# A change to a kernel

A Trainium2 kernel in raw Bass. Each change is traced through the code before it is run; then its result is given, and at the end why.

## The inputs

From the reference program:

~~~python
D_MODEL = 1024
BATCH = 1
SEQ = 512
DEPTH = 2
RMS_EPS = 1e-6
NEG_INF = -1e30
Q_BLOCK = 128
GLA_HEADS = 4
GLA_DK = 64
GLA_DV = 128
GLA_GATE_RANK = 16
GLA_TAU = 16.0
GLA_CHUNK = 64
DSA_HEADS = 4
DSA_HEAD_DIM = 64
IDX_HEADS = 8
IDX_DIM = 32
DSA_TOPK = 256
MLA_HEADS = 4
MLA_Q_RANK = 192
MLA_KV_RANK = 128
MLA_NOPE_DIM = 64
MLA_ROPE_DIM = 32
MLA_V_DIM = 64
MLA_QK_DIM = MLA_NOPE_DIM + MLA_ROPE_DIM
ROPE_THETA = 10000.0
D_FF = 4 * D_MODEL
GLA_WIDTH = GLA_HEADS * GLA_DV
DSA_WIDTH = DSA_HEADS * DSA_HEAD_DIM
MLA_WIDTH = MLA_HEADS * MLA_V_DIM
D_MIX = GLA_WIDTH + DSA_WIDTH + MLA_WIDTH
IN_SPLITS = (
    GLA_HEADS * GLA_DK,
    GLA_HEADS * GLA_DK,
    GLA_WIDTH,
    GLA_WIDTH,
    GLA_GATE_RANK,
    DSA_WIDTH,
    DSA_WIDTH,
    DSA_WIDTH,
    IDX_HEADS * IDX_DIM,
    IDX_DIM,
    IDX_HEADS,
    MLA_Q_RANK,
    MLA_KV_RANK,
    MLA_ROPE_DIM,
)
D_IN = sum(IN_SPLITS)
kernel_name = "hybrid_gla_dsa_mla_parallel_heads"
def setup_inputs(seed: int = 0) -> dict:
    key = jax.random.key(seed)
    ks = jax.random.split(key, 24)
    f32 = jnp.float32
    def dense(k, shape, fan_in, scale=1.0):
        return jax.random.normal(k, shape, f32) * (scale * fan_in ** -0.5)
    def gain(k, shape):
        return 1.0 + 0.02 * jax.random.normal(k, shape, f32)
    res_scale = (2 * DEPTH) ** -0.5
    return {
        "x": jax.random.normal(ks[0], (BATCH, SEQ, D_MODEL), f32),
        "attn_norm": gain(ks[1], (DEPTH, D_MODEL)),
        "w_in": dense(ks[2], (DEPTH, D_MODEL, D_IN), D_MODEL),
        "gla_gate_up": dense(ks[3], (DEPTH, GLA_GATE_RANK, GLA_HEADS * GLA_DK), GLA_GATE_RANK),
        "gla_gate_bias": 0.1 * jax.random.normal(ks[4], (DEPTH, GLA_HEADS * GLA_DK), f32),
        "gla_out_norm": gain(ks[5], (DEPTH, GLA_HEADS, GLA_DV)),
        "dsa_q_norm": gain(ks[6], (DEPTH, DSA_HEAD_DIM)),
        "dsa_k_norm": gain(ks[7], (DEPTH, DSA_HEAD_DIM)),
        "dsa_out_norm": gain(ks[8], (DEPTH, DSA_HEADS, DSA_HEAD_DIM)),
        "mla_q_latent_norm": gain(ks[9], (DEPTH, MLA_Q_RANK)),
        "mla_kv_latent_norm": gain(ks[10], (DEPTH, MLA_KV_RANK)),
        "mla_w_uq": dense(ks[11], (DEPTH, MLA_Q_RANK, MLA_HEADS * MLA_QK_DIM), MLA_Q_RANK),
        "mla_w_ukv": dense(ks[12], (DEPTH, MLA_KV_RANK, MLA_HEADS * (MLA_NOPE_DIM + MLA_V_DIM)), MLA_KV_RANK),
        "mla_q_norm": gain(ks[13], (DEPTH, MLA_QK_DIM)),
        "mla_k_norm": gain(ks[14], (DEPTH, MLA_QK_DIM)),
        "mla_out_norm": gain(ks[15], (DEPTH, MLA_HEADS, MLA_V_DIM)),
        "w_out": dense(ks[16], (DEPTH, D_MIX, D_MODEL), D_MIX, res_scale),
        "mlp_norm": gain(ks[17], (DEPTH, D_MODEL)),
        "w_up": dense(ks[18], (DEPTH, D_MODEL, D_FF), D_MODEL),
        "w_down": dense(ks[19], (DEPTH, D_FF, D_MODEL), D_FF, res_scale),
    }
def setup_inputs(seed=0):
    import zlib
    import numpy as np
    out = dict(_drawn_inputs(seed))
    spreads = {}
    factors = {'gla_gate_bias': 3.843,
     'gla_out_norm': 6.698,
     'dsa_q_norm': 6.673,
     'dsa_k_norm': 6.726,
     'dsa_out_norm': 6.32,
     'mla_q_latent_norm': 7.266,
     'mla_kv_latent_norm': 4.711,
     'mla_q_norm': 6.879,
     'mla_k_norm': 7.346,
     'mla_out_norm': 5.911,
     'mlp_norm': 3.119}
    for name, (base, spread) in spreads.items():
        noise = np.random.default_rng([zlib.crc32(name.encode()), seed]).standard_normal(out[name].shape)
        drawn = base * np.exp(spread * noise) if base else spread * noise
        out[name] = __import__('jax').numpy.asarray(drawn.astype(out[name].dtype))
    for name, factor in factors.items():
        out[name] = (out[name] * factor).astype(out[name].dtype)
    return out
~~~

## The kernel

This version passes the check below. Parts that the changes do not touch are left out, as marked.

~~~python
from contextlib import ExitStack
import numpy as np
import concourse.bass as bass
from concourse import mybir
F32 = mybir.dt.float32
F32R = mybir.dt.float32r
ALU = mybir.AluOpType
ACT = mybir.ActivationFunctionType
P = 128
T = 512
D = 1024
KB = D // P
TB = T // P
# ... lines 14 to 18 left out
GLA_H, GLA_DK, GLA_DV, RANK, TAU, CHUNK = 4, 64, 128, 16, 16.0, 64
H, DH = 4, 64
IDX_H, IDX_D = 8, 32
# ... lines 22 to 25 left out
QK = NOPE + ROPE
# ... lines 27 to 29 left out
GQ, GK, GV, GG, GLR, DQ, DK, DV, IQ, IK, IW, CQ, CKV, KR, D_IN = _C
UNITS = ["iq0", "iq1", "small", "dv", "dv", "dv", "cq", "ckv", "dq0", "dq1", "dk0", "dk1",
         "gq0", "gq1", "gk0", "gk1", "gg0", "gg1", "gg2", "gg3", "gv", "gv", "gv", "gv"]
# ... lines 33 to 39 left out
DVW = H * DH + IDX_H + RANK
DV_BLOCKS = [(0, 3), (3, 6), (6, 8)]
G_ATTN, G_MLP, G_BIAS, G_GLA, G_DQ, G_DK, G_DSA, G_QLAT, G_KVLAT, G_MQ, G_MK, G_MLA = (
# ... lines 43 to 59 left out
        self.sem = ctx.enter_context(nc.semaphore(name))
        self.per, self.start = per, start
    def at(self, layer, k):
        return self.sem, layer * self.per + (self.start + k + 1)
# ... lines 64 to 66 left out
USES = (
    [("iq0", 0), ("xstat", 6), ("iq1", 1), ("rcol", 7), ("small", 0),
     ("dv0", 4), ("dv1", 5), ("dv2", 6), ("dv3", 7), ("cq", 1), ("glr", 6)]
    + [(f"rel{i}", 2 + i % 2) for i in range(3 * IDX_H)]
    + [("ckv", 0), ("gz0", 4), ("gz1", 5), ("dq0", 1), ("cqst", 6), ("ckvst", 7)]
    + [("dq1", 0), ("dqst0", 2), ("mq0", 4), ("dk0", 1), ("mqst0", 6), ("mrot0", 7)]
    + [("dqst1", 3), ("mq1", 5), ("dk1", 0), ("mqst1", 6), ("mrot1", 7), ("dkst0", 2), ("mq2", 4)]
    + [("gq0", 1), ("mqst2", 6), ("mrot2", 7), ("dkst1", 3), ("mq3", 5)]
    + [("gq1", 0), ("mqst3", 6), ("mrot3", 7), ("krot", 2), ("mk0", 4)]
# ... lines 76 to 89 left out
class Banks:
# ... lines 91 to 101 left out
    def filled(self, l, name):
        b, _, k = self.place[name]
        return self.fill[b], l * self.fills[b] + (k + 1)
    def vacant(self, l, name):
        b, k, _ = self.place[name]
        return self.free[b], l * self.per[b] + (k + 1)
    def freed(self, l, name):
        b, k, _ = self.place[name]
        return self.free[b], l * self.per[b] + (k + 2)
    def on_fill(self, name):
        return self.fill[self.place[name][0]], 1
    def on_read(self, name):
        return self.free[self.place[name][0]], 1
NORMS = (["cqst", "ckvst", "dqst0", "mqst0", "dqst1", "mqst1", "dkst0", "mqst2", "dkst1", "mqst3"]
         + [f"mkst{h}" for h in range(H)] + [f"gst{h}" for h in range(GLA_H)]
# ... lines 117 to 123 stand in the diff
        slab = ctx.enter_context(nc.sbuf_tensor("slab", [P, 207 * 256], F32))
        del slab
        base = (base + 31) // 32 * 32
        cursor = [base]
        def place(name, shape, dt=F32, at=None):
            words = int(np.prod(shape[1:]))
            off = cursor[0] if at is None else at
            if at is None:
                cursor[0] += (4 * words + 31) // 32 * 32
                assert cursor[0] <= base + 207 * 1024, (name, cursor[0] - base)
            t = nc.alloc_sbuf_tensor_at(name, list(shape), dt, offset=off)
            return t, off
        x, _ = place("x", [P, KB, T])
        xgh, _ = place("xgh", [P, KB, T], F32R)
# ... lines 138 to 143 left out
        ke, ke0 = place("ke", [P, 2, TB, 256])
        gvt, _ = place("gvt", [P, TB, GLA_H * GLA_DV])
# ... lines 146 to 163 left out
        gg, _ = place("gg", [P, GLA_H, T])
        sel, _ = place("sel", [P, SEL_AT[4]])
        dvt, _ = place("dvt", [P, TB, DVW])
        pb, pb0 = place("pb", [P, 2, T])
# ... lines 168 to 173 left out
        tf, _ = place("tf", [P, 2, T])
# ... lines 175 to 178 left out
        ones, _ = place("ones", [P, P])
        rcol, _ = place("rcol", [P, TB])
# ... lines 181 to 193 left out
        def gain(c, lo=0, hi=P):
            return par[lo:hi, c:c + 1]
        B = Banks(ctx, nc)
        def S(name, per=1, start=0):
# ... lines 198 to 213 left out
        zeroed = S("zeroed", 6)
# ... lines 215 to 219 left out
        exp_ready = S("exp_ready", 2)
        nsq_ready = S("nsq_ready", N_NORM)
        nrs_ready = S("nrs_ready", N_NORM, start=1)
        nrs_used = S("nrs_used", N_NORM, start=2)
# ... lines 224 to 227 left out
        gexp_ready = S("gexp_ready", GLA_H)
# ... lines 229 to 244 left out
        act_chain = S("act_chain", ACT_LINKS)
        block = ctx.enter_context(nc.Block())
        def unit_done(l, u):
            if u >= N_IN:
                return B.filled(l, f"out{u - N_IN}")
            if UNITS[u] == "dv":
                return B.filled(l, "dv3") if u == 5 else token_spent.at(l, u - 3)
            if UNITS[u] == "gv":
                return B.filled(l, "gv3") if u == 23 else token_spent.at(l, u - 20 + 2)
            return B.filled(l, UNITS[u])
# ... lines 255 to 257 left out
        def norm_index(name):
            return NORMS.index(name)
# ... lines 260 to 274 left out
        def _(pool):
            pool.memset(ones[:], 1.0).then_inc(ones_ready.sem, 1)
            def sum_squares(l, half):
                for k in range(KB):
# ... lines 279 to 283 left out
                    else:
                        pool.wait_ge(*sq_summed.at(l, e - 1))
                        op = pool.tensor_tensor(lnb[:], lnb[:], sqb[:, k % 2], ALU.add)
                    op.then_inc(sq_summed.sem, 1)
            with pool.Fori(0, DEPTH) as l:
# ... lines 289 to 293 left out
                pool.memset(ikp[:], 0.0).then_inc(zeroed.sem, 1)
                pool.memset(dqp[:], 0.0).then_inc(zeroed.sem, 1)
                pool.memset(gqp[:], 0.0).then_inc(zeroed.sem, 1)
                pool.wait_ge(*lo_ready.at(l, POOL_LOW[0] + AHEAD - 1))
                for u in POOL_LOW:
# ... lines 299 to 301 left out
                    if u == 7:
                        pool.wait_ge(*B.filled(l, "rel23"))
                        alone(pool)
                        pool.memset(sct[:], 0.0).then_inc(zeroed.sem, 1)
                    if u == 19:
                        pool.wait_ge(*B.filled(l, "mv1"))
                        alone(pool)
                    if u in (19, 21):
                        pool.memset(ke[:, (u - 19) // 2], 0.0).then_inc(zeroed.sem, 1)
                sum_squares(l, 1)
                with pool.Fori(0, GROUPS) as g:
                    for d in range(KB):
                        pool.wait_ge(dn_freed[d % 2].sem, l * 16 + g * 4 + (d // 2 + 2))
                        pool.tensor_tensor(x[:, d], x[:, d], rsb[:, d % 2], ALU.add).then_inc(x_ready.sem, 1)
        @block.tensor
        def _(pe):
            def weights_ready(l, u):
                pe.wait_ge(*lo_ready.at(l, u))
            def n_block(k):
                return slice(k * P, (k + 1) * P)
# ... lines 322 to 336 left out
            def token_units(l, u0, blocks, width, stem):
                for i, (ka, kb) in enumerate(blocks):
# ... lines 339 to 341 left out
                    for tb in range(TB):
                        bank = B[f"{stem}{tb}"]
                        if i == 0:
                            pe.wait_ge(*B.vacant(l, f"{stem}{tb}"))
                        for k in range(ka, kb):
                            c = (k - ka) * width
                            r_h, r_l = wh[:, s, c:c + width], wl[:, s, c:c + width]
                            a_h = xgh[:, k, tb * P:(tb + 1) * P]
                            a_l = xgl[:, k, tb * P:(tb + 1) * P]
# ... lines 351 to 354 left out
                        if i == len(blocks) - 1 and tb < TB - 1:
                            m.then_inc(*B.on_fill(f"{stem}{tb}"))
# ... lines 357 to 360 left out
            def stat(l, name, lhsT, rhs, rows=P):
                pe.wait_ge(*nsq_ready.at(l, norm_index(name)))
                pe.wait_ge(*B.vacant(l, name))
                pe.matmul(B[name][0:rows, :], lhsT, rhs, start=True, stop=True).then_inc(*B.on_fill(name))
            def sq_of(name):
                return sqb[:, norm_index(name) % 2]
            pe.wait_ge(const_loaded, 16)
            pe.wait_ge(*ones_ready.at(0, 0))
            with pe.Fori(0, DEPTH) as l:
# ... lines 370 to 373 left out
                def total(name, half):
                    pe.wait_ge(*sq_summed.at(l, half * KB + KB - 1))
                    pe.wait_ge(*B.vacant(l, name))
                    pe.matmul(B[name][:], ones[:], lnb[:], start=True, stop=True).then_inc(*B.on_fill(name))
                def mla_q(h):
                    name = f"mq{h}"
                    pe.wait_ge(*nrs_used.at(l, 0))
# ... lines 381 to 386 left out
                def mla_q_rest(h):
                    stat(l, f"mqst{h}", ones[0:QK, 0:QK], sq_of(f"mqst{h}")[0:QK], QK)
# ... lines 389 to 391 left out
                    pe.matmul(B[f"mrot{h}"][64:QK], con[64:QK, C_ROT:C_ROT + ROPE], tf[64:QK, h % 2],
                              start=True, stop=True).then_inc(*B.on_fill(f"mrot{h}"))
                def mla_k(h):
                    name = f"mk{h}"
                    pe.wait_ge(*nrs_used.at(l, 1))
# ... lines 397 to 400 left out
                def mla_k_stat(h):
                    name = f"mkst{h}"
                    pe.wait_ge(*nsq_ready.at(l, norm_index(name)))
                    pe.wait_ge(*krsq_ready.at(l, 0))
                    pe.wait_ge(*B.vacant(l, name))
                    pe.matmul(B[name][0:QK], ones[0:NOPE, 0:QK], sq_of(name)[0:NOPE], start=True, stop=False)
                    pe.matmul(B[name][0:QK], ones[64:QK, 0:QK], cqn[64:QK, 1], start=False, stop=True)\
                        .then_inc(*B.on_fill(name))
                def mla_v(i):
                    name = f"mv{i}"
                    pe.wait_ge(*B.vacant(l, name))
                    vcols = par[:, W_UKV:N_PAR].rearrange("p (h c) -> p h c", h=H)[:, :, NOPE:NOPE + DH]
                    for j in range(2):
                        tb = 2 * i + j
                        m = pe.matmul(B[name][:, j * 256:(j + 1) * 256], ckvn[:, tb * P:(tb + 1) * P], vcols,
                                      start=True, stop=True)
                    m.then_inc(*B.on_fill(name))
                unit(0, before=x_part)
                total("xstat", 0)
                unit(1)
                pe.wait_ge(*rb_ready.at(l, 0))
                pe.wait_ge(*B.vacant(l, "rcol"))
                for tb in range(TB):
                    m = pe.transpose(B["rcol"][:, tb * P:(tb + 1) * P], rb[:, tb * P:(tb + 1) * P], ident)
                m.then_inc(*B.on_fill("rcol"))
                unit(2)
                token_units(l, 3, DV_BLOCKS, DVW, "dv")
                unit(6)
                pe.wait_ge(*B.freed(l, "dv3"))
                pe.wait_ge(*B.vacant(l, "glr"))
                for tb in range(TB):
                    m = pe.transpose(B["glr"][0:RANK, tb * P:(tb + 1) * P],
                                     dvt[:, tb, DVW - RANK:DVW], ident)
                m.then_inc(*B.on_fill("glr"))
                pe.wait_ge(*B.freed(l, "iq1"))
                pe.wait_ge(*ik_ready.at(l, 3))
                for i, (qb, h) in enumerate(REL):
                    pe.wait_ge(*B.vacant(l, f"rel{i}"))
                    n = (qb + 1) * P
                    pe.matmul(B[f"rel{i}"][:, 0:n], iqT[:, h // 4, qb * P:(qb + 1) * P], ikp[:, h % 4, 0:n],
                              start=True, stop=True).then_inc(*B.on_fill(f"rel{i}"))
                unit(7)
                pe.wait_ge(*B.freed(l, "glr"))
                for pr in range(2):
                    pe.wait_ge(*B.vacant(l, f"gz{pr}"))
# ... lines 446 to 448 left out
                pe.wait_ge(*nsq_ready.at(l, 0))
                pe.wait_ge(*B.vacant(l, "cqst"))
                pe.matmul(B["cqst"][:], ones[:], sqb[:, 0], start=True, stop=False)
                pe.matmul(B["cqst"][:], ones[0:64, :], lnb[0:64], start=False, stop=True)\
                    .then_inc(*B.on_fill("cqst"))
                stat(l, "ckvst", ones[:], sq_of("ckvst"))
# ... lines 455 to 491 left out
                for pr in range(2):
                    pe.wait_ge(*kend_ready.at(l, pr))
                    pe.wait_ge(*B.vacant(l, f"ketr{pr}"))
                    for tb in range(TB):
                        m = pe.transpose(B[f"ketr{pr}"][:, tb * P:(tb + 1) * P],
                                         tf[:, pr, tb * P:(tb + 1) * P], ident)
                    m.then_inc(*B.on_fill(f"ketr{pr}"))
                unit(19)
                token_units(l, 20, [(0, 2), (2, 4), (4, 6), (6, 8)], GLA_H * GLA_DV, "gv")
                for tb in range(TB):
                    pe.wait_ge(*B.freed(l, f"gv{tb}"))
                pe.wait_ge(*B.freed(l, "ketr1"))
                for pr in range(2):
                    for half in range(2):
                        name = f"inc{pr}{half}"
                        pe.wait_ge(*B.vacant(l, name))
                        for c in range(4 * half, min(4 * half + 4, NCHUNK - 1)):
                            for hp in range(2):
                                h = 2 * pr + hp
                                m = pe.matmul(B[name][hp * 64:(hp + 1) * 64, (c % 4) * P:(c % 4 + 1) * P],
                                              ke[:, c % 2, c // 2, h * GLA_DK:(h + 1) * GLA_DK],
                                              gvt[:, c // 2, h * GLA_DV:(h + 1) * GLA_DV], start=True, stop=True)
                        m.then_inc(*B.on_fill(name))
                pe.wait_ge(*B.freed(l, "gq1"))
                pe.wait_ge(*B.freed(l, "gk1"))
                def gla_scores(h):
                    pe.wait_ge(*B.vacant(l, f"gs{h}"))
                    for tb in range(TB):
                        tk = slice(tb * P, (tb + 1) * P)
                        m = pe.matmul(B[f"gs{h}"][:, tk], kinv[:, h // 2, tk], gqp[:, h, tk], start=True, stop=True)
                    m.then_inc(*B.on_fill(f"gs{h}"))
                def gla_out(h):
                    name = f"go{h}"
                    pe.wait_ge(*B.vacant(l, name))
                    pe.wait_ge(*B.freed(l, f"gs{h}"))
                    if h == 0:
                        pe.wait_ge(*B.freed(l, "inc11"))
                    for tb in range(TB):
                        pe.matmul(B[name][:, tb * P:(tb + 1) * P], gvt[:, tb, h * GLA_DV:(h + 1) * GLA_DV],
                                  sct[:, h % 2, tb], start=True, stop=False)
                        for c in (2 * tb, 2 * tb + 1):
# ... lines 533 to 540 left out
                for h in range(GLA_H):
# ... lines 542 to 544 left out
                    if h >= 1:
                        stat(l, f"gst{h - 1}", ones[:], sq_of(f"gst{h - 1}"))
                stat(l, "gst3", ones[:], sq_of("gst3"))
# ... lines 548 to 566 left out
                def weigh(j):
# ... lines 568 to 572 left out
                    pe.wait_ge(*B.freed(l, f"pt{j}"))
                    v = vm if j < H * TB else dvt
# ... lines 575 to 579 left out
                pe.wait_ge(*nrs_used.at(l, norm_index("mkst3")))
                pe.wait_ge(*B.freed(l, "mv1"))
# ... lines 582 to 599 left out
                def mlp_unit(s, waits, src_h, src_l, filled, before=None):
# ... lines 601 to 608 left out
                    m.then_inc(filled.sem, 1)
# ... lines 610 to 633 left out
                pe.wait_ge(*B.freed(l, "out6"))
# ... lines 635 to 643 left out
        def _(act):
# ... lines 645 to 647 left out
            def split(s, loads):
                act.wait_ge(raw_loaded[s], 16 * loads)
                act.activation(wh[:, s], raw[:, s], ACT.Copy).then_inc(hi_ready.sem, 1)
# ... lines 651 to 653 left out
            with act.Fori(0, DEPTH) as l:
                links = [0]
                def link(ins):
                    links[0] += 1
                    ins.then_inc(act_chain.sem, 1)
                    act.wait_ge(*act_chain.at(l, links[0] - 1))
                def next_unit(u):
                    act.wait_ge(*unit_done(l, u))
                    split(u % 2, l * (N_UNIT // 2) + ((u + AHEAD) // 2 + 1))
                def gained(k, e, dst, g):
                    act.activation(dst[:, k], x[:, k], ACT.Copy, scale=gain(g + k)).then_inc(xh_ready.sem, 1)
                    if e >= 2:
                        act.wait_ge(*sq_summed.at(l, e - 2))
                    act.activation(sqb[:, k % 2], x[:, k], ACT.Square).then_inc(sq_ready.sem, 1)
                def square(name, src, rows=slice(0, P), wait=None):
# ... lines 669 to 674 stand in the diff
                    act.wait_ge(*nrs_ready.at(l, i - 1))
                    act.activation(lnb[0:rows], B[name][0:rows, :], ACT.Ln, scale=1.0 / n, bias=eps[0:rows])\
                        .then_inc(*B.on_read(name))
                    act.wait_ge(*B.freed(l, name))
                    act.wait_ge(*nrs_used.at(l, i - 2))
                    act.activation(rsb[0:rows, i % 2], lnb[0:rows], ACT.Exp, scale=-0.5).then_inc(nrs_ready.sem, 1)
                act.wait_ge(par_loaded, 16 * l + 16)
                for k in range(KB):
                    act.wait_ge(*x_ready.at(l, k - KB))
                    gained(k, k, xgh, G_ATTN)
                def tasks(u):
                    if u == 0:
                        act.wait_ge(*B.filled(l, "xstat"))
                        act.activation(rb[:], B["xstat"][:], ACT.Ln, scale=1.0 / D, bias=eps)\
                            .then_inc(*B.on_read("xstat"))
                        act.wait_ge(*B.freed(l, "xstat"))
                        act.activation(rb[:], rb[:], ACT.Exp, scale=-0.5).then_inc(rb_ready.sem, 1)
                    if u == 2:
                        act.wait_ge(*ik_ready.at(l, 0))
                        for j in (0, 1, 3):
                            act.activation(ikp[32 * j:32 * j + 32, j], ikp[64:96, 2], ACT.Copy)\
# ... lines 696 to 698 left out
                    if u == 6:
                        act.wait_ge(*B.filled(l, "glr"))
                        act.activation(glrs[:], B["glr"][0:RANK, :], ACT.Copy).then_inc(*B.on_read("glr"))
                        for i, (qb, h) in enumerate(REL):
                            n = (qb + 1) * P
                            act.wait_ge(*B.filled(l, f"rel{i}"))
                            if i >= 2:
                                act.wait_ge(*rel_used.at(l, i - 2))
                            act.activation(sqb[:, i % 2, 0:n], B[f"rel{i}"][:, 0:n], ACT.Relu)\
                                .then_inc(*B.on_read(f"rel{i}"))
                    if u == 7:
                        for pr in range(2):
                            act.wait_ge(*B.filled(l, f"gz{pr}"))
                            bias = gain(G_BIAS + pr)
                            act.activation(tf[:, pr], B[f"gz{pr}"][:], ACT.Identity, bias=bias)
                            act.activation(e2[:, pr], B[f"gz{pr}"][:], ACT.Abs, bias=bias)\
                                .then_inc(*B.on_read(f"gz{pr}"))
                            act.wait_ge(*B.freed(l, f"gz{pr}"))
                            link(act.activation(e2[:, pr], e2[:, pr], ACT.Exp, scale=-1.0))
                            act.activation(e2[:, pr], e2[:, pr], ACT.Ln, bias=ones[:, 0:1])\
                                .then_inc(gate_ready.sem, 1)
                        act.wait_ge(*rel_used.at(l, 3 * IDX_H - 1))
                        act.wait_ge(*B.freed(l, "cq"))
                        act.activation(lnb[0:64], cqn[0:64, 1], ACT.Square)
                        square("cqst", cqn[:, 0])
                        square("ckvst", ckvn[:], wait=B.freed(l, "ckv"))
                    if u == 8:
                        for pr in range(2):
                            act.wait_ge(*decay_ready.at(l, pr))
                            act.activation(e1[:, pr], tf[:, pr], ACT.Exp, scale=1.0 / TAU)
                            act.activation(e2[:, pr], tf[:, pr], ACT.Exp, scale=-1.0 / TAU)\
                                .then_inc(exp_ready.sem, 1)
                        factor("cqst", Q_RANK)
# ... lines 732 to 753 stand in the diff
                        square("mkst0", B["mk0"][0:NOPE, :], slice(0, NOPE), wait=B.filled(l, "mk0"))
                    if 14 <= u <= 17:
                        if u < 17:
                            h = u - 13
                            square(f"mkst{h}", B[f"mk{h}"][0:NOPE, :], slice(0, NOPE), wait=B.filled(l, f"mk{h}"))
                        factor(f"mkst{u - 14}", QK, QK)
                    if u in (17, 18):
                        i = u - 17
                        act.wait_ge(*B.filled(l, f"mv{i}"))
                        act.activation(vm[:, 2 * i:2 * i + 2], B[f"mv{i}"][:].rearrange("p (t c) -> p t c", t=2), ACT.Copy)\
                            .then_inc(*B.on_read(f"mv{i}"))
                    if 16 <= u <= 19:
                        h = u - 16
                        act.wait_ge(*B.freed(l, f"gg{h}"))
                        if h == 0:
# ... lines 769 to 775 stand in the diff
                def mix_high(j, k):
                    act.wait_ge(*mixf_ready.at(l, j))
                    act.activation(xgh[:, k], tf[:, j % 2], ACT.Copy).then_inc(mixh_ready.sem, 1)
                for h in range(GLA_H):
                    square(f"gst{h}", B[f"go{h}"][:], wait=B.filled(l, f"go{h}"))
                    if h >= 1:
                        factor(f"gst{h - 1}", GLA_DV)
                        mix_high(h - 1, h - 1)
                factor("gst3", GLA_DV)
                mix_high(3, 3)
                def exponentials(j):
                    n = (j % TB + 1) * P
                    scale = (QK if j < H * TB else DH) ** -0.5
                    act.wait_ge(*lg_ready.at(l, j))
                    act.activation(pba[:, j % PLANES, 0:n], pba[:, j % PLANES, 0:n], ACT.Exp, scale=scale,
                                   bias=nb[:, j:j + 1], accum_out=rsum[:, j:j + 1]).then_inc(p_ready.sem, 1)
                def turned(j):
                    n = (j % TB + 1) * P
                    act.wait_ge(*B.filled(l, f"pt{j}"))
                    if j >= PLANES:
                        act.wait_ge(*weighed.at(l, j - PLANES))
                    act.activation(ptba[:, j % PLANES, 0:n], B[f"pt{j}"][:, 0:n], ACT.Copy)\
                        .then_inc(*B.on_read(f"pt{j}"))
                def out_square(b):
                    square(f"aost{b}", B[f"ao{b}"][:], wait=weighed.at(l, PAIR * (b + 1) - 1))
# ... lines 801 to 815 left out
                for d in range(KB):
                    next_unit(N_IN + d)
                    act.wait_ge(*B.freed(l, f"out{d}"))
                    gained(d, KB + d, xmh, G_MLP)
                with act.Fori(0, GROUPS) as g:
                    with act.Fori(0, 4) as p:
                        for s in range(2):
                            act.wait_ge(up_filled[s].sem, l * 16 + g * 4 + p + 1)
                            act.wait_ge(hl_ready.sem, l * 32 + g * 8 + p * 2 + (s + 1))
                            act.activation(tf[:, s], B.t[s][:], ACT.Relu).then_inc(up_freed[s].sem, 1)
                            act.wait_ge(up_freed[s].sem, l * 16 + g * 4 + p + 2)
                            act.activation(hh[:, p * 2 + s], tf[:, s], ACT.Square).then_inc(hh_ready.sem, 1)
# ... lines 828 to 833 left out
        def _(vec):
            for sem in (lo_ready, xl_ready, nrs_ready, nrs_used, weighed, hl_ready, *up_freed, *dn_freed):
                vec.sem_inc(sem.sem, sem.start)
            for freed in B.free:
                vec.sem_inc(freed, 1)
# ... lines 839 to 846 left out
            with vec.Fori(0, DEPTH) as l:
                links = [0]
                def link(ins):
                    links[0] += 1
                    ins.then_inc(vec_chain.sem, 1)
                    vec.wait_ge(*vec_chain.at(l, links[0] - 1))
# ... lines 853 to 855 left out
                def gained_low(k, e, dst_h, dst_l, g):
                    vec.wait_ge(*xh_ready.at(l, e))
                    vec.scalar_tensor_tensor(dst_l[:, k], x[:, k], gain(g + k), dst_h[:, k],
                                             ALU.mult, ALU.subtract).then_inc(xl_ready.sem, 1)
                def evacuate(name, dst, rows=slice(0, P), factor=None):
                    vec.wait_ge(*B.filled(l, name))
                    f = rb[rows] if factor is None else factor
                    vec.tensor_tensor(dst, B[name][rows, :], f, ALU.mult).then_inc(*B.on_read(name))
                def select_step(i):
# ... lines 865 to 867 left out
                    link(vec.max(top, scores_of(qb)))
                    alone(vec)
                    link(vec.match_replace(scores_of(qb), top, scores_of(qb), TAKEN))
                def use_factor(name):
                    vec.wait_ge(*nrs_ready.at(l, norm_index(name)))
                    return rsb[:, norm_index(name) % 2]
                vec.wait_ge(par_loaded, 16 * l + 16)
                for k in range(KB):
                    gained_low(k, k, xgh, xgl, G_ATTN)
                vec.wait_ge(*rb_ready.at(l, 0))
                def dsa_queries(pr):
                    f = use_factor(f"dqst{pr}")
                    if pr == 0:
                        vec.wait_ge(*zeroed.at(l, 1))
                    for hp in range(2):
                        r = slice(64 * hp, 64 * hp + 64)
                        op = vec.scalar_tensor_tensor(dqp[r, 2 * pr + hp], dqr[r, pr], gain(G_DQ, r.start, r.stop),
                                                      f[r], ALU.mult, ALU.mult)
                    op.then_inc(nrs_used.sem, 1)
                def dsa_keys(pr):
                    f = use_factor(f"dkst{pr}")
# ... lines 889 to 899 stand in the diff
                    vec.wait_ge(*B.filled(l, f"mrot{h}"))
                    vec.wait_ge(*qg_ready.at(l, h))
                    after(vec.tensor_tensor(tf[64:QK, h % 2], B[f"mrot{h}"][64:QK, :], sin, ALU.mult),
                          B.on_read(f"mrot{h}")[0], B.freed(l, f"mrot{h}")[1])
                    link(vec.tensor_tensor(tf[64:QK, h % 2], tf[64:QK, h % 2], qT[64:QK, h], ALU.add))
                    f = use_factor(f"mqst{h}")
                    after(vec.tensor_tensor(qT[0:QK, h], tf[0:QK, h % 2], f[0:QK], ALU.mult),
                          nrs_used.sem, nrs_used.at(l, norm_index(f"mqst{h}"))[1])
                def mla_keys(h):
                    f = use_factor(f"mkst{h}")
                    vec.scalar_tensor_tensor(kT[0:NOPE, h], B[f"mk{h}"][0:NOPE, :], gain(G_MK, 0, NOPE), f[0:NOPE],
                                             ALU.mult, ALU.mult).then_inc(*B.on_read(f"mk{h}"))
# ... lines 912 to 918 stand in the diff
                    if u == 0:
                        evacuate("iq0", iqT[:, 0])
                    if u == 1:
                        evacuate("iq1", iqT[:, 1])
                    if u == 2:
                        vec.wait_ge(*B.filled(l, "small"))
                        link(vec.tensor_tensor(cqn[0:64, 1], B["small"][0:64, :], rb[0:64], ALU.mult))
                        vec.wait_ge(*zeroed.at(l, 0))
                        vec.tensor_tensor(ikp[64:96, 2], B["small"][64:96, :], rb[64:96], ALU.mult)\
                            .then_inc(ik_ready.sem, 1)
                        vec.tensor_tensor(kT[64:QK, 0], B["small"][96:P, :], rb[96:P], ALU.mult)\
                            .then_inc(*B.on_read("small"))
                        vec.wait_ge(*B.freed(l, "small"))
                        vec.tensor_scalar(kT[64:QK, 2], kT[64:QK, 0], gain(G_MK, 64, QK), None, ALU.mult)\
                            .then_inc(kr_ready.sem, 1)
                        vec.wait_ge(*kr_ready.at(l, 0))
                        vec.tensor_tensor(kT[64:QK, 3], kT[64:QK, 2], cos, ALU.mult).then_inc(krg_ready.sem, 1)
                        vec.wait_ge(*B.filled(l, "rcol"))
                        vec.tensor_copy(rcol[:].unsqueeze(2),
                                        B["rcol"][:].rearrange("p (t c) -> p t c", t=TB)[:, :, 0:1])\
# ... lines 939 to 945 stand in the diff
                        vec.wait_ge(*B.freed(l, "dv1"))
                        vec.wait_ge(*B.freed(l, "dv2"))
                        vec.wait_ge(*B.freed(l, "dv3"))
                        link(vec.tensor_scalar(iws[:], dvt[:, 1:4, H * DH:H * DH + IDX_H],
                                               float(IDX_H * IDX_D) ** -0.5, None, ALU.mult))
                    if u == 6:
                        evacuate("cq", cqn[:, 0])
                        for i, (qb, h) in enumerate(REL):
                            n = (qb + 1) * P
                            dst = scores_of(qb)
                            vec.wait_ge(*B.freed(l, f"rel{i}"))
                            after(vec.scalar_tensor_tensor(dst, sqb[:, i % 2, 0:n], iws[:, qb - 1, h:h + 1],
                                                           causal(qb) if h == 0 else dst, ALU.mult, ALU.add),
                                  rel_used.sem, rel_used.at(l, i)[1])
                    if u == 7:
                        evacuate("ckv", ckvn[:])
                        for pr in range(2):
                            vec.wait_ge(*gate_ready.at(l, pr))
                            link(vec.scalar_tensor_tensor(e1[:, pr], tf[:, pr], 0.0, e2[:, pr],
                                                          ALU.min, ALU.subtract))
                            vec.tensor_tensor_scan(tf[:, pr], con[:, C_SCAN:C_SCAN + T], e1[:, pr], 0.0,
                                                   ALU.mult, ALU.add).then_inc(decay_ready.sem, 1)
                    if u in (8, 9):
                        evacuate(f"dq{u - 8}", dqr[:, u - 8])
                    if u == 8:
                        f = use_factor("cqst")
                        vec.scalar_tensor_tensor(cqn[:, 0], cqn[:, 0], gain(G_QLAT), f, ALU.mult, ALU.mult)
                        vec.scalar_tensor_tensor(cqn[0:64, 1], cqn[0:64, 1], gain(G_QLAT + 1, 0, 64), f[0:64],
                                                 ALU.mult, ALU.mult).then_inc(nrs_used.sem, 1)
                        f = use_factor("ckvst")
                        vec.scalar_tensor_tensor(ckvn[:], ckvn[:], gain(G_KVLAT), f, ALU.mult, ALU.mult)\
                            .then_inc(nrs_used.sem, 1)
# ... lines 978 to 990 left out
                    if u in (12, 13):
                        pr = u - 12
                        vec.wait_ge(*exp_ready.at(l, pr))
                        vec.wait_ge(*zeroed.at(l, 2))
                        link(vec.scalar_tensor_tensor(kinv[:, pr], rb[:], GLA_DK ** -0.5, e1[:, pr],
                                                      ALU.mult, ALU.mult))
                        vec.wait_ge(*B.filled(l, f"gq{pr}"))
                        vec.tensor_tensor(gqp[0:64, 2 * pr], B[f"gq{pr}"][0:64, :], kinv[0:64, pr], ALU.mult)
                        vec.tensor_tensor(gqp[64:P, 2 * pr + 1], B[f"gq{pr}"][64:P, :], kinv[64:P, pr], ALU.mult)\
                            .then_inc(*B.on_read(f"gq{pr}"))
# ... lines 1001 to 1004 left out
                    if u == 13:
                        mla_queries(3)
                        vec.wait_ge(*B.filled(l, "krot"))
                        vec.wait_ge(*krg_ready.at(l, 0))
                        after(vec.tensor_tensor(kT[64:QK, 0], B["krot"][64:QK, :], sin, ALU.mult),
                              B.on_read("krot")[0], B.freed(l, "krot")[1])
                        link(vec.tensor_tensor(kT[64:QK, 3], kT[64:QK, 3], kT[64:QK, 0], ALU.add))
                    if u in (14, 15):
                        pr = u - 14
                        link(vec.tensor_tensor(e2[:, pr], e2[:, pr], rb[:], ALU.mult))
                        vec.wait_ge(*B.filled(l, f"gk{pr}"))
                        vec.tensor_tensor(kinv[:, pr], B[f"gk{pr}"][:], e2[:, pr], ALU.mult)\
                            .then_inc(*B.on_read(f"gk{pr}"))
                        vec.wait_ge(*B.freed(l, f"gk{pr}"))
                        dec = e1[:, pr].rearrange("p (c t) -> p c t", t=CHUNK)[:, :, CHUNK - 1:CHUNK]
                        vec.tensor_tensor(tf[:, pr].rearrange("p (c t) -> p c t", t=CHUNK),
                                          kinv[:, pr].rearrange("p (c t) -> p c t", t=CHUNK),
                                          dec.to_broadcast([P, NCHUNK, CHUNK]), ALU.mult)\
                            .then_inc(kend_ready.sem, 1)
                    if 14 <= u <= 17:
                        mla_keys(u - 14)
                    if 16 <= u <= 19:
# ... lines 1027 to 1042 stand in the diff
                steps = 3 * (TOPK // 8)
                per_slot = {u: 4 for u in range(7, 19)}
                done = 0
                for u in range(N_IN):
                    if u not in POOL_LOW:
                        low_part(u % 2, hi_ready.at(l, u + AHEAD))
                    tasks(u)
                    for i in range(done, done + per_slot.get(u, 0)):
                        select_step(i)
                    done += per_slot.get(u, 0)
                assert done == steps
                for qb in (1, 2, 3):
                    link(vec.tensor_scalar(scores_of(qb), scores_of(qb), TAKEN * 0.5, NEG, ALU.is_gt, ALU.mult))
                vec.wait_ge(*zeroed.at(l, 3))
                for pr in range(2):
                    for c in range(NCHUNK - 1):
                        name = f"inc{pr}{c // 4}"
                        inc = B[name][:, (c % 4) * P:(c % 4 + 1) * P]
                        if c % 4 == 0:
                            vec.wait_ge(*B.filled(l, name))
# ... lines 1063 to 1065 left out
                        else:
                            op = vec.scalar_tensor_tensor(st[:, c + 1, pr], st[:, c, pr],
                                                          e1[:, pr, c * CHUNK + CHUNK - 1:c * CHUNK + CHUNK], inc,
                                                          ALU.mult, ALU.add)
                        if last:
                            op.then_inc(*B.on_read(name))
                            vec.wait_ge(*B.freed(l, name))
                        else:
                            link(op)
                def masked_scores(h):
                    vec.wait_ge(*B.filled(l, f"gs{h}"))
                    if h >= 2:
                        vec.wait_ge(*B.filled(l, f"go{h - 2}"))
                    src = B[f"gs{h}"][:].rearrange("p (t c) -> p t c", t=TB)
                    for hp in range(2):
                        r = slice(64 * hp, 64 * hp + 64)
                        m = con[r, C_GM:C_GM + CHUNK].unsqueeze(1).to_broadcast([64, TB, CHUNK])
                        op = vec.tensor_tensor(sct[r, h % 2, :, r], src[r, :, r], m, ALU.mult)
                    op.then_inc(*B.on_read(f"gs{h}"))
                def mix(j, name, bank, g, gate=None):
                    f = use_factor(name)
                    op = vec.scalar_tensor_tensor(tf[:, j % 2], B[bank][:], gain(g), f, ALU.mult, ALU.mult)
                    op.then_inc(*B.on_read(bank))
                    vec.wait_ge(*B.freed(l, bank))
                    if gate is None:
                        vec.sem_inc(mixf_ready.sem, 1)
                    else:
                        vec.tensor_tensor(tf[:, j % 2], tf[:, j % 2], gg[:, gate], ALU.mult)\
                            .then_inc(mixf_ready.sem, 1)
                    vec.sem_inc(nrs_used.sem, 1)
                def mix_low(j):
                    vec.wait_ge(*mixh_ready.at(l, j))
                    vec.tensor_tensor(xgl[:, MIXED[j]], tf[:, j % 2], xgh[:, MIXED[j]], ALU.subtract)\
# ... lines 1099 to 1106 left out
                def mask_max(j):
                    qb = j % TB
                    n = (qb + 1) * P
                    scale = (QK if j < H * TB else DH) ** -0.5
                    mask = scores_of(qb) if j >= H * TB and qb >= 1 else causal(qb)
                    vec.wait_ge(*B.filled(l, f"lg{j}"))
                    if j >= PLANES:
                        vec.wait_ge(*B.filled(l, f"pt{j - PLANES}"))
                    alone(vec)
                    vec.tensor_tensor_reduce(pba[:, j % PLANES, 0:n], B[f"lg{j}"][:, 0:n], mask, 1.0, -3.4e38,
                                             ALU.add, ALU.max, mx[:, j:j + 1]).then_inc(*B.on_read(f"lg{j}"))
                    vec.wait_ge(*B.freed(l, f"lg{j}"))
                    vec.tensor_scalar(nb[:, j:j + 1], mx[:, j:j + 1], -scale, None, ALU.mult)\
                        .then_inc(lg_ready.sem, 1)
                def normalise(j):
                    n = (j % TB + 1) * P
                    vec.wait_ge(*p_ready.at(l, j))
                    link(vec.reciprocal(rinv[:, j:j + 1], rsum[:, j:j + 1]))
# ... lines 1125 to 1143 left out
                for d in range(KB):
                    low_part(d % 2, hi_ready.at(l, N_IN + d + AHEAD))
                    vec.wait_ge(*B.filled(l, f"out{d}"))
                    vec.tensor_tensor(x[:, d], x[:, d], B[f"out{d}"][:], ALU.add).then_inc(*B.on_read(f"out{d}"))
                    gained_low(d, KB + d, xmh, xml, G_MLP)
                def hidden_group(g):
                    with vec.Fori(0, 4) as p:
                        for s in range(2):
                            vec.wait_ge(hh_ready.sem, l * 32 + g * 8 + p * 2 + (s + 1))
                            vec.tensor_tensor(sqb[:, s], tf[:, s], tf[:, s], ALU.mult).then_inc(hid_ready.sem, 1)
# ... lines 1154 to 1167 left out
                vec.wait_ge(*B.filled(l, "mstat"))
                vec.tensor_scalar(rb[:], B["mstat"][:], 1.0 / D, EPS, ALU.mult, ALU.add).then_inc(*B.on_read("mstat"))
                vec.wait_ge(*B.freed(l, "mstat"))
# ... lines 1171 to 1179 left out
def weight_stream(w_in, w_out, w_up, w_down):
    cols = {"iq": IQ, "dq": DQ, "dk": DK, "gq": GQ, "gk": GK, "gg": GG}
# ... lines 1182 to 1185 left out
    for l in range(DEPTH):
        n = l * N_UNIT
        token = 0
        for u, name in enumerate(UNITS):
# ... lines 1190 to 1196 left out
            elif name == "dv":
                a, b = DV_BLOCKS[u - 3]
                rows, c = (a * P, b * P), np.r_[DV:DV + H * DH, IW:IW + IDX_H, GLR:GLR + RANK]
            elif name == "gv":
                rows, c = (2 * (u - 20) * P, 2 * (u - 19) * P), np.r_[GV:GV + GLA_H * GLA_DV]
            else:
                c0 = cols[name[:2]] + P * int(name[2:])
# ... lines 1204 to 1216 left out
def parameter_blocks(a):
    par = np.zeros((DEPTH, P, N_PAR), a["attn_norm"].dtype)
    for l in range(DEPTH):
# ... lines 1220 to 1230 left out
        q[0:QK, G_MQ] = a["mla_q_norm"][l]
# ... lines 1232 to 1274 left out
~~~

## The check

Each version is built for the chip and then run in the instruction-level simulator with its race detector on. The run must end, and the outputs must be finite and agree with the reference within bounds. A version can fail by a data race, a semaphore race, a deadlock, NaN or inf, wrong values, a read of memory that it has not written, or a refusal by the build. The simulator fills memory that was never written with NaN and refuses most reads of bytes that still belong to an earlier tile. The race detector takes semaphore waits and drains, with what follows from them, as order. Queue order serves between TensorE's matmuls and transposes, except in the row-tile case below; on another engine it does not order a compute instruction's write after an earlier compute instruction's read, whatever the distance. It also counts as data races, when nothing orders them, two engines on one PSUM bank and 32-partition quadrant, reads included; two matmuls from different row tiles of one tiling mode into one bank and quadrant; and two Pool instructions in which different Q7 cores both read or both write the same 16 partitions, the cores being counted from each operand's start partition. A wait on an engine's compute instruction covers its earlier compute instructions. Most reads of SBUF or PSUM bytes last written under another tensor's name are refused, padding included.

## Change 1, to the kernel above

~~~diff
--- before.py
+++ after.py
@@ -117,7 +117,7 @@
          + [f"aost{b}" for b in range(4)])
 N_NORM = len(NORMS)
 VEC_LINKS = 400
-ACT_LINKS = 2
+ACT_LINKS = 6
 def build_trunk(nc, x_in, stream, params, consts, out):
     with ExitStack() as ctx:
         base = nc.sbuf_base if isinstance(nc.sbuf_base, int) else nc.sbuf_base()
@@ -669,6 +669,14 @@
                     if wait is not None:
                         act.wait_ge(*wait)
                     act.activation(sqb[rows, norm_index(name) % 2], src, ACT.Square).then_inc(nsq_ready.sem, 1)
+                def query_square(h):
+                    square(f"mqst{h}", B[f"mq{h}"][0:QK, :], slice(0, QK), wait=B.filled(l, f"mq{h}"))
+                    if h == 0:
+                        act.wait_ge(*exp_ready.at(l, 1))
+                    if h >= 2:
+                        act.wait_ge(*nrs_used.at(l, norm_index(f"mqst{h - 2}")))
+                    act.activation(tf[0:QK, h % 2], B[f"mq{h}"][0:QK, :], ACT.Copy, scale=gain(G_MQ, 0, QK))\
+                        .then_inc(*B.on_read(f"mq{h}"))
                 def factor(name, n, rows=P):
                     i = norm_index(name)
                     act.wait_ge(*B.filled(l, name))
@@ -732,22 +740,22 @@
                         factor("ckvst", KV_RANK)
                         square("dqst0", dqr[:, 0], wait=B.freed(l, "dq0"))
                     if u == 9:
-                        square("mqst0", B["mq0"][0:QK, :], slice(0, QK), wait=B.filled(l, "mq0"))
+                        query_square(0)
                         factor("dqst0", DH)
                         square("dqst1", dqr[:, 1], wait=B.freed(l, "dq1"))
                     if u == 10:
                         factor("mqst0", QK, QK)
-                        square("mqst1", B["mq1"][0:QK, :], slice(0, QK), wait=B.filled(l, "mq1"))
+                        query_square(1)
                         factor("dqst1", DH)
                         square("dkst0", dkn[:, 0], wait=B.freed(l, "dk0"))
                     if u == 11:
                         factor("mqst1", QK, QK)
-                        square("mqst2", B["mq2"][0:QK, :], slice(0, QK), wait=B.filled(l, "mq2"))
+                        query_square(2)
                         factor("dkst0", DH)
                         square("dkst1", dkn[:, 1], wait=B.freed(l, "dk1"))
                     if u == 12:
                         factor("mqst2", QK, QK)
-                        square("mqst3", B["mq3"][0:QK, :], slice(0, QK), wait=B.filled(l, "mq3"))
+                        query_square(3)
                         factor("dkst1", DH)
                     if u == 13:
                         factor("mqst3", QK, QK)
@@ -769,7 +777,28 @@
                             act.wait_ge(*nrs_used.at(l, norm_index("dqst1")))
                         if h >= 2:
                             act.wait_ge(*gg_ready.at(l, h - 2))
-                        act.activation(pb[:, h % 2], gg[:, h], ACT.Exp, scale=-1.0).then_inc(gexp_ready.sem, 1)
+                        link(act.activation(pb[:, h % 2], gg[:, h], ACT.Exp, scale=-1.0))
+                        act.activation(pb[:, h % 2], pb[:, h % 2], ACT.Identity, bias=ones[:, 0:1])\
+                            .then_inc(gexp_ready.sem, 1)
+                    if u == 5:
+                        for tb in range(2):
+                            act.wait_ge(*B.filled(l, f"dv{tb}"))
+                            act.wait_ge(*B.freed(l, "rcol"))
+                            act.activation(dvt[:, tb], B[f"dv{tb}"][:, 0:DVW], ACT.Copy, scale=rcol[:, tb:tb + 1])\
+                                .then_inc(*B.on_read(f"dv{tb}"))
+                    if u == 22:
+                        act.wait_ge(*zeroed.at(l, 5))
+                        for pr in range(2):
+                            act.wait_ge(*B.filled(l, f"ketr{pr}"))
+                            src = B[f"ketr{pr}"][:].rearrange("p (t c) -> p t c", t=TB)
+                            cols = slice(pr * P, (pr + 1) * P)
+                            act.activation(ke[0:64, 0, :, cols], src[0:64], ACT.Copy)
+                            act.activation(ke[64:P, 1, :, cols], src[64:P], ACT.Copy).then_inc(*B.on_read(f"ketr{pr}"))
+                    if u == 23:
+                        for tb in range(2):
+                            act.wait_ge(*B.filled(l, f"gv{tb}"))
+                            act.activation(gvt[:, tb], B[f"gv{tb}"][:], ACT.Copy, scale=rcol[:, tb:tb + 1])\
+                                .then_inc(*B.on_read(f"gv{tb}"))
                 for u in range(N_IN):
                     next_unit(u)
                     tasks(u)
@@ -889,11 +918,6 @@
                     vec.scalar_tensor_tensor(dkn[:, pr], dkn[:, pr], gain(G_DK), f, ALU.mult, ALU.mult)\
                         .then_inc(nrs_used.sem, 1)
                 def mla_gain(h):
-                    if h == 0:
-                        vec.wait_ge(*exp_ready.at(l, 1))
-                    vec.wait_ge(*nsq_ready.at(l, norm_index(f"mqst{h}")))
-                    vec.tensor_scalar(tf[0:QK, h % 2], B[f"mq{h}"][0:QK, :], gain(G_MQ, 0, QK), None, ALU.mult)\
-                        .then_inc(*B.on_read(f"mq{h}"))
                     vec.wait_ge(*B.freed(l, f"mq{h}"))
                     vec.tensor_tensor(qT[64:QK, h], tf[64:QK, h % 2], cos, ALU.mult).then_inc(qg_ready.sem, 1)
                 def mla_queries(h):
@@ -912,7 +936,6 @@
                     vec.tensor_tensor(kT[64:QK, h], kT[64:QK, 3], f[64:QK], ALU.mult).then_inc(nrs_used.sem, 1)
                 def silu(h):
                     vec.wait_ge(*gexp_ready.at(l, h))
-                    link(vec.tensor_scalar(pb[:, h % 2], pb[:, h % 2], 1.0, None, ALU.add))
                     link(vec.reciprocal(pb[:, h % 2], pb[:, h % 2]))
                     vec.tensor_tensor(gg[:, h], gg[:, h], pb[:, h % 2], ALU.mult).then_inc(gg_ready.sem, 1)
                 def tasks(u):
@@ -939,7 +962,7 @@
                             .then_inc(*B.on_read("rcol"))
                         vec.wait_ge(*B.freed(l, "rcol"))
                     if u == 5:
-                        for tb in range(TB):
+                        for tb in range(2, TB):
                             vec.wait_ge(*B.filled(l, f"dv{tb}"))
                             vec.tensor_scalar(dvt[:, tb], B[f"dv{tb}"][:, 0:DVW], rcol[:, tb:tb + 1], None, ALU.mult)\
                                 .then_inc(*B.on_read(f"dv{tb}"))
@@ -1027,16 +1050,8 @@
                         evacuate(f"gg{u - 16}", gg[:, u - 16])
                     if 17 <= u <= 20:
                         silu(u - 17)
-                    if u == 22:
-                        vec.wait_ge(*zeroed.at(l, 5))
-                        for pr in range(2):
-                            vec.wait_ge(*B.filled(l, f"ketr{pr}"))
-                            src = B[f"ketr{pr}"][:].rearrange("p (t c) -> p t c", t=TB)
-                            cols = slice(pr * P, (pr + 1) * P)
-                            link(vec.tensor_copy(ke[0:64, 0, :, cols], src[0:64]))
-                            vec.tensor_copy(ke[64:P, 1, :, cols], src[64:P]).then_inc(*B.on_read(f"ketr{pr}"))
                     if u == 23:
-                        for tb in range(TB):
+                        for tb in range(2, TB):
                             vec.wait_ge(*B.filled(l, f"gv{tb}"))
                             vec.tensor_scalar(gvt[:, tb], B[f"gv{tb}"][:], rcol[:, tb:tb + 1], None, ALU.mult)\
                                 .then_inc(*B.on_read(f"gv{tb}"))
~~~

### Trace

1. The diff, hunk by hunk.
 - `ACT_LINKS` goes from 2 to 6.
 - New `query_square(h)` on ACT: a square of `mq{h}`, then a scaled Copy into `tf[0:QK, h % 2]` that carries `on_read(mq{h})`. Four calls replace four squares at u 9 to 12.
 - ACT u 16 to 19: the Exp into `pb` is linked, then Identity with bias `ones[:, 0:1]` increments `gexp_ready`.
 - ACT u 5: `dvt[:, 0:2]` from banks `dv0` and `dv1`. ACT u 22: `ke` from `ketr0/1`. ACT u 23: `gvt[:, 0:2]` from `gv0/1`.
 - Vector: the gain multiply and two waits leave `mla_gain`, the +1 leaves `silu`, `dv` and `gv` keep tb 2 and 3, and the `ketr` copies go.

2. Link count. ACT links in one layer: u 7 has two (pr 0, 1), and u 16 to 19 has four, so six. `act_chain.at(l, k)` is `l * 6 + k + 1`. The layer 1 waits run from 7 to 12, which the total matches. Vector loses six links (four in `silu`, two for `ketr`). The printed vector links come nowhere near 400, so that constant cannot be an exact visible count; how the chain is brought to 400 stands in left-out lines, and nothing is held against it.

3. `query_square(0)`. Could ACT overwrite `tf[:, 0]` while its own Exps at u 8 still read it? `act.wait_ge(*exp_ready.at(l, 1))` waits for the second Exp pair, and that covers both planes. The vector scan that wrote `tf` is behind `decay_ready`.

4. `query_square(2)` rewrites plane 0. The last vector read is `qT[0:QK, h] = tf * f`, whose increment is `nrs_used` at mqst0, index 3. ACT waits for exactly that. Could the wait deadlock? `factor("mqst1")`, index 5, already waits `nrs_used.at(l, 3)` just before it, so no new cycle arises. For h = 3 the index is 5, and `factor("mqst2")`, index 7, waits it too. The PE read for `mrot{h}` lies before the vector's `filled(mrot{h})` wait.

5. `mla_gain` without its waits. Vector now waits `freed(mq{h})`, raised by the ACT Copy, and that covers the earlier square and the `exp_ready` work. The bank has one reader engine. Scale `gain(G_MQ, 0, QK)` is a [96, 1] operand from partition 0, of the kind `gained` already hands to ACT.

6. `silu`. Exp writes `pb[:, h % 2]`, `link` waits for completion, and Identity reads and rewrites it. For h >= 2 `gg_ready.at(l, h - 2)` keeps the plane from being overwritten early. `ones` was already a bias at u 7. Vector's reciprocal follows `gexp_ready`, so this part is ordered.

7. `dv` on ACT, PSUM side. From `USES`, `dv0` is bank 4, `dv1` 5, `dv2` 6 and `dv3` 7. ACT reads 4 and 5 while vector reads 6 and 7, so no bank is shared. `rcol` comes from vector and `B.freed(l, "rcol")` guards it.

8. `dv` on ACT, consumers of `dvt`. Vector's `iws` reads `dvt[:, 1:4]` after `freed(dv1)`, `freed(dv2)` and `freed(dv3)`; it is covered. The next reader is PE, after `unit(6)`:
 `pe.wait_ge(*B.freed(l, "dv3"))`, `pe.wait_ge(*B.vacant(l, "glr"))`, then `for tb in range(TB): pe.transpose(..., dvt[:, tb, DVW - RANK:DVW], ident)`.
 It reads tb 0, 1, 2 and 3. Before the change one engine wrote all four, tb 3 last, so the increment for `dv3` covered 0 to 2. Now tb 0 and 1 come from ACT, whose increments go to the free semaphores of banks 4 and 5. Does either printed wait reach them? `freed(dv3)` is bank 7, raised by vector. `vacant(glr)` is bank 6, whose previous use is `dv2`, also vector. Neither covers ACT.

9. Could an indirect path order them? Vector's u 5 block waits `filled(dv2)`, `filled(dv3)` and the earlier `rcol` work; its waits on `freed(dv1)` follow the `dv3` increment, and nothing after that increment is behind PE's wait. Before its block, vector or Pool may wait on a weight split, but ACT issues `next_unit(5)`, with its split, before `tasks(5)`. Weights for unit 6 were split still earlier, since the slot reuse `split(u % 2, ...)` runs ahead by `AHEAD`. Unit 6 fills `cq` on bank 1, whose previous use is `iq1`, not `dv0` or `dv1`. Banks 4 and 5 are next claimed by `gz0` and `gz1`, after the transposes. The body of `unit` is left out, but none of the printed waits ahead of the transposes lead past ACT's u 5 copies.

10. Concrete first trip, l = 0: ACT sees `filled(dv3)`, runs the split, then copies `dvt[:, 0]` and `dvt[:, 1]`. Vector frees bank 7 when it finishes tb 3. PE finishes `unit(6)` and transposes `dvt[:, 0, 264:280]` with no semaphore from ACT in between. ACT may well be done in time, because unit 6 is a long run of matmuls, so values may come out right. The Trainium skill's overview says engines are independent and synchronise only through semaphores, so time alone gives no order. This is a write and a read of the same SBUF bytes by two engines, unordered.

11. `ketr` on ACT at u 22. `zeroed.at(l, 5)` covers Pool's memsets of both `ke` planes. The two copies write disjoint planes and partitions. PE waits `freed(ketr1)`, and that covers the earlier ACT copies.

12. `gv` split. PE waits `freed(gv{tb})` for each of the four tb, so both engines' writes are covered there. `rcol` was waited on at u 5. This contrast confirms that only the `glr` consumer relied on one last increment.

13. Weighing. No build refusal, space growth or wait cycle appears. Steps 8 to 10 give an unordered ACT write against a PE read on every schedule as far as semaphores go; stale or unwritten data would need ACT to be late, which is less likely. The forecast is that the race detector reports `dvt` tb 0 or 1 between ACT's u 5 copy and PE's `glr` transpose in the first layer.

Verdict before the run: it fails with a data race (chance of passing: 6 in 100).

### Result

The version failed with a data race.

~~~text
RaceCondition: Single-core race (core 0)
READ(dvt_79) without proper synchronization with prior op WRITE(dvt_79) which is Activation instruction #32, but this READ is only synchronized with Activation instructions through #31.
Prior Instruction I-2871 : ACT Activation wait:S[bank7_freed]>=R[Activation_tmp_2864] out=[dt.float32@dvt_79_set:[[1120, 128], [1, 280]]] in=[dt.float32@bank4_set:[[512, 128], [1, 280]], 0, dt.float32@rcol_93_set:[[4, 128], [1, 1]], 0] func=ActivationFunctionType.Copy  update:S[bank4_freed]++1
Current Instruction I-669 :  PE Matmult wait:S[bank6_freed]>=R[PE_tmp_666] out=[dt.float32@bank6_set:[[512, 16], [1, 128]]] in=[dt.float32@con_90_set:[[2401, 128], [1, 128]], dt.float32@dvt_79_set+264:[[1120, 128], [1, 16]]] start_tensor_calc=True stop_tensor_calc=True is_transpose=True tile_size=(128, 32) tile_position=(0, 0) 
~~~

## Trying a fix

Steps 7 to 10 found this fault: Activation #32, I-2871, writes `dvt` tb 0 from bank 4; PE I-669 reads `dvt`+264 after bank 6's wait, covered only through #31. PE must wait for `freed(dv1)`: that later ACT copy covers both blocks.

~~~diff
--- before.py
+++ after.py
@@ -427,4 +427,5 @@
                 token_units(l, 3, DV_BLOCKS, DVW, "dv")
                 unit(6)
+                pe.wait_ge(*B.freed(l, "dv1"))
                 pe.wait_ge(*B.freed(l, "dv3"))
                 pe.wait_ge(*B.vacant(l, "glr"))
~~~

`freed(dv1)` orders both ACT copies before the transposes, and `freed(dv3)` still covers vector's two. ACT's u 5 work needs `dv3` and `rcol`, both filled earlier on PE, so no cycle appears. Bank 5's next increment, for `gz1`, follows this wait. The `gv` and `ketr` consumers already have covering waits. The remaining risk is a fault that the early stop hid, in left-out lines or in moved work later in the layer. Chance of passing: 88 in 100.

The patched version passed the check.

The run confirms that one wait on `freed(dv1)` closes the race, and the check found no second fault behind it; the patched version was not run on a chip. The patch cures the fault and keeps the whole change. It gives up only the start of the tb 0 transpose before ACT's tb 1 copy has ended. The printed consumers of `gv` and `ketr` need no such mending.

## Why change 1 failed

The deciding rule is the Trainium skill's overview: engines run in parallel and synchronise only through semaphores. In the passing kernel vector wrote all four `dvt` blocks, tb 3 last, so `freed(dv3)` covered the other three; no wait on a second writing engine was needed. A chip is exposed as well: PE could read unwritten or previous-layer values if ACT lags. Not run.

The trace in hindsight. The forecast was right. Step 8 decided it: it asked which engine raises each of the two semaphores and found neither to be ACT's. Step 10 named the `dvt[:, 0, 264:280]` read that the message prints. The result settles step 9's doubt about the left-out body of `unit`: nothing there orders PE after ACT's tb 0 copy. Step 2 rested on left-out lines for the 400 vector links. Step 12's contrast holds for the `gv` split: the patched version passed with no new wait there. Its last sentence goes too far, since `freed(ketr1)` is also one last increment; it still covers both `ketr` blocks because ACT makes all of those copies, as step 11 found. The trace named no second fault, and the run showed none.

To carry over. When part of a loop's writes moves to another engine, list every reader of the buffer and check that semaphore waits, direct or through another engine, order it after each engine that writes the bytes it reads, since one engine's last increment need not cover the blocks that the other engine writes.
